# A change to a kernel

A Trainium2 kernel in raw Bass. Each change is traced through the code before it is run; then its result is given, and at the end why.

## The inputs

From the reference program:

~~~python
D_MODEL = 1024
BATCH = 1
SEQ = 512
DEPTH = 2
GRID_W = 64
CTX_LEN = 256
N_MIXERS = 2
N_HEADS = 16
HEAD_DIM = D_MODEL // N_HEADS
NA_KH = 8
NA_KW = 16
SWA_KV_HEADS = 4
SWA_GROUP = N_HEADS // SWA_KV_HEADS
SWA_WINDOW = 128
SWA_BLOCK = 128
D_FF = 4 * D_MODEL
ROPE_BASE = 10000.0
NORM_EPS = 1e-6
NEG_INF = -1e30
N_NA_LAYERS = (DEPTH + 1) // 2
N_SWA_LAYERS = DEPTH // 2
EPS = 1e-6
DA_HEADS = 8
DA_QK_DIM = 64
DA_V_DIM = 2 * DA_QK_DIM
DA_WIDTH = DA_HEADS * DA_V_DIM
Q_BLOCK = 128
ML_HEADS = 4
ML_QK_DIM = 128
ML_V_DIM = 256
ML_WIDTH = ML_HEADS * ML_V_DIM
ML_CHUNK = 128
CONV_WIDTH = 4
SG_GROUPS = 8
SG_CHUNK = 128
SG_WIDTH = 2 * D_MODEL
SG_GROUP_DIM = SG_WIDTH // SG_GROUPS
EVEN_SIZES = (
    DA_HEADS * 2 * DA_QK_DIM,
    DA_HEADS * 2 * DA_QK_DIM,
    DA_WIDTH,
    DA_WIDTH,
    2 * ML_HEADS * ML_QK_DIM,
    ML_WIDTH,
    ML_HEADS,
    ML_HEADS,
    ML_WIDTH,
    ML_WIDTH,
)
EVEN_IN = sum(EVEN_SIZES)
ODD_SIZES = (SG_WIDTH, SG_WIDTH, SG_WIDTH)
def setup_inputs(seed=0):
    out = dict(first_inputs(seed))
    for name, value in second_inputs(seed + 1).items():
        if name != "x":
            out[name + "_2"] = value
    return out
def setup_inputs(seed=0):
    import zlib
    import numpy as np
    out = dict(_drawn_inputs(seed))
    spreads = {}
    factors = {'g_mix': 8.0,
     'g_mlp': 2.837,
     'na_q_gain': 8.0,
     'na_k_gain': 8.0,
     'na_rpb': 8.0,
     'swa_q_gain': 8.0,
     'swa_k_gain': 8.0,
     'swa_sink': 8.0,
     'l0_b_igate_2': 64.0,
     'l0_conv_b_2': 28.59,
     'l0_lambda_q1_2': 18.622,
     'l0_lambda_k1_2': 3.608,
     'l0_lambda_q2_2': 3.496,
     'l0_lambda_k2_2': 200.0,
     'l1_sg_norm_g_2': 29.44,
     'l0_pre_g_2': 3.869,
     'l0_b_fgate_2': 3.567,
     'l0_da_head_g_2': 8.0,
     'l0_ml_head_g_2': 8.0,
     'l0_post_g_2': 6.79,
     'l1_pre_g_2': 4.105,
     'l1_b_spatial_2': 7.535,
     'l1_post_g_2': 7.058}
    for name, (base, spread) in spreads.items():
        noise = np.random.default_rng([zlib.crc32(name.encode()), seed]).standard_normal(out[name].shape)
        drawn = base * np.exp(spread * noise) if base else spread * noise
        out[name] = __import__('jax').numpy.asarray(drawn.astype(out[name].dtype))
    for name, factor in factors.items():
        out[name] = (out[name] * factor).astype(out[name].dtype)
    return out
~~~

## The kernel

This version passes the check below. Parts that the changes do not touch are left out, as marked.

~~~python
# ... lines 1 to 4 stand in the diff
ALU = mybir.AluOpType
ACT = mybir.ActivationFunctionType
F32 = mybir.dt.float32
F32R = mybir.dt.float32r
AX_X = mybir.AxisListType.X
P = 128
DM = 1024
KT = DM // P
LAT = 512
CTX = 256
TOK = LAT + CTX
# ... lines 16 to 25 left out
CHUNK = 2048
# ... lines 27 to 52 left out
    def __init__(self, sem):
        self.sem, self.base = sem, CREDIT
    def plan(self, before=(), body=(), rounds=0, after=()):
# ... lines 56 to 60 left out
    def at(self, name, i=None, back=0):
        before, body, after = self.parts
        if name in before:
            return self.base + before.index(name) + 1
        if name in after:
            return self.base + len(before) + len(body) * self.rounds + after.index(name) + 1
        const = self.base + len(before) + body.index(name) + 1 - back * len(body)
        return i * len(body) + const
    def so_far(self, i=None):
        before, body, _ = self.parts
# ... lines 71 to 83 left out
        before, body, _ = self.parts
# ... lines 85 to 90 left out
    def __init__(self, logs, order):
        self.logs, self.order = logs, order
        self.names = [g for g, _, _ in order]
# ... lines 94 to 106 left out
def own(eng, log, i=None):
    eng.wait_ge(log.sem, log.so_far(i))
# ... lines 109 to 121 left out
    m.raw = sb("w_raw", [P, 2, CHUNK])
# ... lines 123 to 126 left out
    m.mod = sb("mod", [P, 2, 6, KT, 2])
    m.gsc = sb("gsc", [P, 2, 2, KT, 2])
    m.misc = sb("misc", [P, 8])
    m.ada_in, m.ada_loads = [sem("ada_in0"), sem("ada_in1")], [0, 0]
    m.bank = ctx.enter_context(nc.psum_tensor("bank", [P, 8, 512], F32))
    m.lin = [m.bank[:, 2 * b:2 * b + 2, :].rearrange("p a b -> p (a b)") for b in range(4)]
# ... lines 133 to 135 left out
    m.A, m.D, m.G, m.E = (Steps(sem(x)) for x in
                          ("scalar_steps", "vector_steps", "gpsimd_steps", "tensor_steps"))
# ... lines 138 to 153 left out
def col(m, name):
    a, b = VEC[name]
    return m.vec[:, a:b]
# ... lines 157 to 162 left out
def prefetch_loop(sp, m, rounds, widths, last=0):
# ... lines 164 to 177 left out
def split_hi(act, m, const, mult, i, width=CHUNK):
# ... lines 179 to 186 left out
def split_lo(pool, m, c, s, width=CHUNK):
    pool.wait_ge(m.hi_split, m.s0 + c + 1)
    low_part(pool, m, s, width).then_inc(m.lo_split, 1)
# ... lines 190 to 211 left out
def keep_busy(pe, m, out, n):
    for _ in range(n):
        pe.matmul(out, cst(m, "ones"), m.cst[:, 0:LAT], start=True, stop=True)
def spans(tok):
    return [(0, LAT, 0)] + ([(LAT, TOK, 1)] if tok > LAT else [])
def project(pe, m, out, slot, ncols, c0, tok, width=P, ready=None):
# ... lines 218 to 243 left out
    def __init__(self, m, sq, acc, rstd):
        self.m, self.sq, self.acc, self.rstd, self.n = m, sq, acc, rstd, m.stats_used
        m.stats_used += 1
# ... lines 247 to 250 left out
    def rooted(self):
        return self.m.st_rooted.at(self.n + 1)
# ... lines 253 to 273 left out
        act.activation(self.rstd, out, ACT.Ln, bias=m.misc[:, 0:1], scale=1.0 / DM).then_inc(m.st_logged.sem)
        act.wait_ge(*m.st_logged.at(self.n + 1))
        act.activation(self.rstd, self.rstd, ACT.Exp, scale=-0.5).then_inc(m.st_rooted.sem)
# ... lines 277 to 279 left out
    sq0, sq1, acc, rstd = (m.h[:, 2 * x:2 * x + 2, LAT:TOK] for x in range(4))
# ... lines 281 to 284 left out
    def __init__(self, m, sq, acc, rstd, tok):
        self.m, self.sq, self.acc, self.rstd, self.tok = m, sq, acc, rstd, tok
    def act(self, act, second):
        m, A, D, E, tok = self.m, self.m.A, self.m.D, self.m.E, self.tok
# ... lines 289 to 300 left out
        m, D = self.m, self.m.D
# ... lines 302 to 306 left out
        A, D = self.m.A, self.m.D
# ... lines 308 to 312 left out
class Ahead:
    def __init__(self, m, first, second, slots):
        self.m, self.loads = m, (first, second)
        self.landed_in = [m.shared("ahead_in0"), m.shared("ahead_in1")]
        self.hi, self.lo = m.shared("ahead_hi"), m.shared("ahead_lo")
        for s in range(2):
            m.spent(f"ahead_in{s}", 16 * len(self.loads[s]))
        m.spent("ahead_hi", slots)
        m.spent("ahead_lo", slots)
    def width(self, s):
        return max(cols.stop for cols, *_ in self.loads[s])
    def load(self, sp, s):
        for cols, src, *part in self.loads[s]:
            dst = self.m.raw[:, s, cols]
            if len(src.shape) == 3:
                dst = dst.rearrange("p (k n) -> p k n", k=KT)
            if part:
                dst = dst[:, :, part[0]]
            sp.dma_start(dst, src).then_inc(self.landed_in[s].sem, 16)
# ... lines 332 to 337 left out
    def low_quarter(self, eng, s, x):
# ... lines 339 to 343 left out
        if x == 3:
            ins.then_inc(self.lo.sem)
    def low(self, eng, s):
        m, w = self.m, slice(0, self.width(s))
        eng.wait_ge(*self.hi.at(s + 1))
        low_part(eng, m, s, w.stop).then_inc(self.lo.sem)
def grid(tokens):
    return tokens.rearrange("p (r c) -> p r c", r=GRID_H)
# ... lines 352 to 358 stand in the diff
        self.scaled, self.high, self.low = (m.shared("norm_" + x) for x in ("scaled", "high", "low"))
        for x in ("scaled", "high", "low"):
            m.spent("norm_" + x, len(self.items))
# ... lines 362 to 366 left out
    def act(self, act, first=0, last=None):
# ... lines 368 to 375 left out
    def dve(self, dve):
        m = self.m
        def scale(n):
            k, a, b, w = self.items[n]
            if n >= len(self.tmp):
                dve.wait_ge(*self.low.at(n - len(self.tmp) + 1))
# ... lines 382 to 389 left out
        def low(n):
            k, a, b, w = self.items[n]
            dve.wait_ge(*self.high.at(n + 1))
            if self.shift is None:
                ins = dve.tensor_tensor(m.ul[:, k, a:b], self.place(n), m.uh[:, k, a:b].bitcast(F32), ALU.subtract)
            else:
# ... lines 396 to 401 stand in the diff
                scale(n + 1)
            low(n)
# ... lines 404 to 426 left out
def prologue(nc, m):
    A, D, E = m.A, m.D, m.E
# ... lines 429 to 439 left out
        norm = Norm(m, sb("n_sq", [P, 2, TOK]), sb("n_acc", [P, TOK]), m.rstd, TOK)
# ... lines 441 to 544 left out
class Modulation:
    LAST = N_ADA - 1
    def __init__(self, m, sb):
        self.m = m
        self.ring = sb("ada_ring", [P, 3, CHUNK // 2])
        self.acc = sb("ada_acc", [P, 3, 2, 2 * P])
        self.landed = [Count(m.ada_ring_in[x], 32) for x in range(3)]
        self.step = Count(m.sem("ada_steps"))
# ... lines 553 to 555 left out
    def load(self, sp, h, chunk, part):
        src = self.m.stream[chunk] if isinstance(chunk, int) else self.m.stream[bass.ds(chunk, 1)].rearrange(
            "a p w -> p (a w)")
        w = slice(part * CHUNK // 2, (part + 1) * CHUNK // 2)
        sp.dma_start(self.ring[:, h, :], src[:, w]).then_inc(self.landed[h].sem, 16)
    def done(self, halves):
        return self.step.sem, self.step.base + 8 * halves
    def rows(self, dve, h, place, part, first=0, last=4):
        m, at = self.m, self.step
# ... lines 565 to 584 left out
    def added(self, dve, out, c):
# ... lines 586 to 588 left out
    def biased(self, dve, c):
        l, s, k = mod_at(self.m, c)
        b = col(self.m, "ada_b")[:, 2 * c:2 * c + 2][:, :, None].broadcast_to([P, 2, 2])
        return dve.tensor_tensor(self.m.mod[:, l, s, k, :], self.m.mod[:, l, s, k, :], b, ALU.add)
    def columns(self, pe, out, place):
        for t in range(2):
            for x in range(2):
# ... lines 596 to 602 stand in the diff
    with ExitStack() as ctx:
# ... lines 604 to 610 stand in the diff
            after = Stats(m, (relu[:, 0, 0, :], relu[:, 0, 1, :]), relu[:, 1, 0, :], rstd)
        else:
            after = late_stats(m)
        coming = Ahead(m, first, second, 2)
        square = sb("square", [P, 2, tok])
        hid_h, hid_l = sb("hid_hi", [P, 2, 2, tok], F32R), sb("hid_lo", [P, 2, 2, tok], F32R)
        ada = Modulation(m, sb) if layer == 0 else None
# ... lines 618 to 636 left out
        else:
            D.plan(up_dve("a") + up_dve("b"), down("x", "e_") + up_dve("c") + down("y", "e_") + up_dve("d"),
                   rounds, down("v", "e_") + down("w", "e_"))
# ... lines 640 to 648 stand in the diff
                        sp.wait_ge(m.lo_split, m.s0 + i * 4 + u + 1)
                        load_chunk(sp, m, u % 2, N_ADA + m.c0 + i * 4 + u + 2, CHUNK)
# ... lines 651 to 657 left out
                    sp.wait_ge(*ada.done(1))
                    ada.load(sp, 0, 25, 1)
                    weights(2)
                    sp.wait_ge(*ada.done(2))
                    modulation(0, 0)
                    weights(3)
                    sp.wait_ge(*ada.done(3))
                    modulation(0, 1)
                    sp.wait_ge(*ada.done(4))
# ... lines 667 to 699 left out
            def _(act):
# ... lines 701 to 727 left out
                for k in range(KT):
                    act.wait_ge(D.sem, D.at(f"e_w{k}"))
                    after.square(act, k, m.h[:, k, :] if layer == 0 else quarters(m.h[:, k, 0:LAT]))
                coming.high(act, 1)
                after.root(act, m.lin[1][:, 0:tok] if layer == 0 else quarters(m.lin[1][:, 0:tok]))
            @block.gpsimd
# ... lines 734 to 739 stand in the diff
                    wait_chunk(pe, m, 0)
                    wh, wl = (w[:, 0, :].rearrange("p (k n) -> p k n", k=KT) for w in (m.wh, m.wl))
                    for a, b, w in spans(tok):
                        for k in range(KT):
                            pe.wait_ge(*norm.ready(k, w))
# ... lines 745 to 750 left out
                def modulation(i):
                    pe.wait_ge(*ada.done(i * 6 + 4))
                    ada.turn(pe, place("x", 7)[:, 0:LAT], 1)
                    ada.turn(pe, place("x", 7)[:, LAT:2 * LAT], 2).then_inc(*E.mark("ada_c"))
                def modulation_a(i):
                    pe.wait_ge(*ada.done(i * 6 + 6))
# ... lines 757 to 765 left out
                def down_(g, par, c, slot, hidden, waits):
# ... lines 767 to 771 left out
                    for n in range(KT):
                        if ada and g == "w" and n == 7:
                            pe.wait_ge(*ada.done(48))
# ... lines 775 to 780 left out
                        for a, b, _ in spans(tok):
                            for k in range(2):
                                last = mm3(pe, place(g, n)[:, a:b], wh[:, k, n * P:n * P + P],
# ... lines 784 to 790 stand in the diff
# ... lines 791 to 805 left out
                down_("w", 1, 4 * rounds + 3, 1, [("lo_d1", (z,))],
# ... lines 807 to 813 stand in the diff
# ... lines 814 to 878 left out
                else:
                    up("b", 1, None)
                    with dve.Fori(0, rounds) as i:
                        down_("x", i)
# ... lines 883 to 888 stand in the diff
                    dve.wait_ge(E.sem, E.at("ada_w"))
                    ada.added(dve, place("w", 4)[:, 0:LAT], 47).then_inc(*D.mark("ada_w"))
                    for c in (45, 46):
# ... lines 892 to 904 stand in the diff
    m.c0 += chunks
    m.s0 += chunks if splits is None else splits
    for log in (m.A, m.D, m.E, m.G):
        log.close()
class Attention:
    def __init__(self, sb, m, units, s_sb, sink=None, kn="kn", v_step="e_v"):
        self.m, self.units, self.s_sb, self.sink, self.kn, self.v_step = m, units, s_sb, sink, kn, v_step
        n = len(units)
        self.n = n
        self.per = n // len({u["head"] for u in units})
        self.e = sb("e", [P, 2, TOK])
        self.stat = sb("stat", [P, n, 8])
        a, d, e, self.order = [], [], ["s0", "s1"], []
        d += self.max_names(0) + self.max_names(1)
        a += self.exp_names(0)
        for u in range(n):
            if u + 1 < n:
                a += self.exp_names(u + 1)
            a += [f"e_pt{u}"]
            d += self.norm_names(u)
            if u + 2 < n:
                d += self.max_names(u + 2)
                e += [f"s{u + 2}"]
            e += [f"pt{u}"]
            self.order.append((f"pt{u}", (u + 1) % 2, "A"))
            if u % self.per == self.per - 1:
                hd = u // self.per
                a += [f"yh{hd}"]
                d += [f"e_y{hd}"]
                e += [f"y{hd}"]
                self.order.append((f"y{hd}", u % 2, "D"))
        self.a, self.d, self.e_names = a, d, e
# ... lines 937 to 983 left out
        m, D = self.m, self.m.D
        bank, st = m.lin[2 + u % 2], self.stat[:, u, :]
# ... lines 986 to 1011 left out
        m, D, st = self.m, self.m.D, self.stat[:, u, :]
# ... lines 1013 to 1027 left out
        m, D = self.m, self.m.D
# ... lines 1029 to 1045 left out
        bank, near = m.lin[2 + u % 2], self.near(u)
# ... lines 1047 to 1082 left out
    def __init__(self, sem, base=0):
        self.sem, self.base = sem, base
    def at(self, n):
        return self.sem, self.base + n
class Linear:
    def __init__(self, m, banks, done, free):
        self.banks, self.done, self.free = [m.bank[:, b, :] for b in banks], done, free
        self.count = len(self.banks)
    def out(self, n):
        return self.banks[n % self.count]
# ... lines 1093 to 1098 left out
def na_stage(nc, m):
    A, D, E = m.A, m.D, m.E
    QK, NEAR = 3, 4
    with ExitStack() as ctx:
# ... lines 1103 to 1108 left out
        s_sb = sb("s", [P, 2, LOC])
# ... lines 1110 to 1116 stand in the diff
        def count(name):
# ... lines 1118 to 1121 left out
        lin_done, lin_free = count("lin_done"), [count("lin_free0"), count("lin_free1")]
# ... lines 1123 to 1126 left out
        lin = Linear(m, (0, 1), lin_done, lin_free)
# ... lines 1128 to 1132 left out
        fills = [("qk", 0), ("vv", 0)]
# ... lines 1134 to 1138 left out
        projected, summed_sq = (0, 1, 3), (2, 4, 5)
        chunk_at, c = {}, 8
        for n, at in ((3, (1, 3)), (4, (7,)), (5, (9,)), (6, (12,)), (7, (14,)), (8, (17,)), (9, (19,)), (10, (22,)),
                      (11, (24,)), (12, (27,)), (13, (29,)), (14, (32, 33)), (15, (34, 36))):
# ... lines 1143 to 1149 left out
        order = [("qk", 0, x) for x in range(6)] + [("vv", 0, x) for x in range(3)]
# ... lines 1151 to 1182 left out
            return bias[:, hd, (0, 1, 1, 2)[t], :].rearrange("p (r c) -> p c r", c=GRID_W)[:, a:b, :]
# ... lines 1184 to 1190 stand in the diff
                    n, (kind, j) = fill[f], f
                    s = n % 2
                    if n >= 2:
                        sp.wait_ge(*chunk_lo.at(n - 1))
                    if kind == "qk":
                        sp.dma_start(m.raw[:, s, :], m.stream[N_ADA + 3 * j]).then_inc(chunk_in[s].sem, 16)
                    else:
                        for p in range(2):
                            c = N_ADA + 3 * (2 * j + p) + (1 if kind == "vv" else 2)
                            sp.dma_start(m.raw[:, s, p * KT * P:(p + 1) * KT * P],
                                         m.stream[c, :, 0:KT * P]).then_inc(chunk_in[s].sem, 16)
                def load_bias(i, block, done):
                    for r in range(GRID_H):
                        c, o = ((0, 6 - r) if r < 7 else (GRID_W, 0))
                        c, o = c + (0, 16, 48)[block], o * GRID_W
                        sp.dma_start(bias[r:P:GRID_H, :, block, :],
                                     m.in_bias[2 * i:2 * i + 2, c:c + 16, o:o + LAT].rearrange(
                                         "h p w -> p h w")).then_inc(done.sem, 16)
# ... lines 1209 to 1250 left out
            def _(pool):
                for n in range(1, len(fills)):
                    s = n % 2
                    pool.wait_ge(*chunk_hi.at(n + 1))
# ... lines 1255 to 1260 stand in the diff
                    n = fill[f]
# ... lines 1262 to 1280 left out
                def values(j, p):
# ... lines 1282 to 1377 left out
            def _(dve):
# ... lines 1379 to 1466 left out
                for G, (i, t) in enumerate(groups):
# ... lines 1468 to 1487 left out
                    if G in chunk_at:
# ... lines 1489 to 1492 left out
                        if c % 24 // 4 in (1, 4):
                            dve.wait_ge(*lin.read(n))
# ... lines 1495 to 1501 stand in the diff
# ... lines 1502 to 1506 left out
                def qk_first():
                    pe.wait_ge(*chunk_lo.at(fill["qk", 0] + 1))
                    wh, wl = columns(("qk", 0), 0), columns(("qk", 0), 1)
                    for k in range(KT):
                        pe.wait_ge(*norm.ready(k))
# ... lines 1512 to 1680 left out
                        scores(G + 2)
# ... lines 1682 to 1688 stand in the diff
    return after
def key_loads(m, at):
    out = []
    for g in range(KV_HEADS):
        part = slice(g % 2 * DH, g % 2 * DH + DH)
# ... lines 1694 to 1700 stand in the diff
        sb = scratch(nc, ctx, m)
# ... lines 1702 to 1707 left out
        s_sb = sb("s", [P, 2, 3 * P + 1])
# ... lines 1709 to 1715 stand in the diff
            return Count(m.sem("swa_" + name))
# ... lines 1717 to 1719 left out
        lin_done, lin_free = count("lin_done"), [count("lin_free0"), count("lin_free1")]
        squared, rstd_done = count("squared"), count("rstd")
        by_sin, by_cos, added, roped = count("by_sin"), count("by_cos"), count("added"), count("roped")
# ... lines 1723 to 1726 left out
        lin = Linear(m, (0, 1), lin_done, lin_free)
# ... lines 1728 to 1731 left out
        fills = [("q", 0), ("kk", 0), ("vv", 0), ("q", 1), ("q", 2), ("wo", 0), ("q", 3), ("wo", 1), ("wo", 2), ("wo", 3)]
# ... lines 1733 to 1741 left out
        order = [("q", 0, 0), ("q", 0, 1), ("kk", 0, 0), ("q", 0, 2), ("q", 0, 3), ("kk", 0, 1)]
# ... lines 1743 to 1779 left out
        def near(t):
            a, b = max(0, t - 1) * P, min(4, t + 2) * P
# ... lines 1782 to 1788 stand in the diff
                    n, (kind, j), s = fill[f], f, slot[f]
                    if n >= 4:
                        sp.wait_ge(*chunk_lo.at(n - 3))
                    if kind == "q":
                        sp.dma_start(m.raw[:, s, :], m.stream[PRE + 3 * j]).then_inc(chunk_in[s].sem, 16)
                    elif kind == "wo":
                        sp.dma_start(m.raw[:, s, :], m.stream[PRE + 3 * j + 2]).then_inc(chunk_in[s].sem, 16)
                    else:
                        for g in range(KV_HEADS):
# ... lines 1798 to 1803 stand in the diff
                             m.in_cst[:, CST["cos"][0]:CST["sin"][1]]).then_inc(tables_in.sem, 16)
                sp.dma_start(band[:, :], m.in_cst[:, CST["band"][0]:CST["band"][1]]).then_inc(tables_in.sem, 16)
                for f in fills[4:5]:
                    load(f)
# ... lines 1808 to 1810 left out
                for s in range(2):
                    sp.wait_ge(*chunk_lo.at(len(fills) - 3 + s))
                    load_chunk(sp, m, s, PRE + 3 * KV_HEADS + s, CHUNK)
            @block.gpsimd
            def _(pool):
                for n, f in list(enumerate(fills))[2:]:
# ... lines 1817 to 1822 stand in the diff
# ... lines 1823 to 1826 left out
                def square(f, p):
# ... lines 1828 to 1833 left out
                    act.activation(x_of(f, p), out, ACT.Copy,
                                   scale=col(m, f[0][0] + "_swa")).then_inc(lin.free[n % 2].sem)
# ... lines 1836 to 1847 left out
                def values(p):
# ... lines 1849 to 1925 left out
            def _(dve):
# ... lines 1927 to 2015 left out
                for k in range(KT):
# ... lines 2017 to 2019 left out
                    if 1 <= k < 5:
                        w = slice((k - 1) * LAT, k * LAT)
# ... lines 2022 to 2028 stand in the diff
# ... lines 2029 to 2038 left out
                def queries_first():
                    wh, wl = columns(m.wh, ("q", 0)), columns(m.wl, ("q", 0))
                    for k in range(KT):
                        pe.wait_ge(*norm.ready(k))
# ... lines 2043 to 2145 left out
                def weigh(G):
# ... lines 2147 to 2156 left out
                    for k in range(n + 2):
                        tile = a // P + k if k < n else 4 + k - n
                        for hd in range(2):
                            p = pt[:, hd, k * P:k * P + P] if k < n or w == CTX else pt[
                                :, 2, hd * CTX + (k - n) * P:hd * CTX + (k - n + 1) * P]
# ... lines 2162 to 2168 stand in the diff
                swaps(("q", 0), 0)
                keys(0, 1)
# ... lines 2171 to 2201 left out
                        scores(G + 2)
# ... lines 2203 to 2209 stand in the diff
    return after
def add_y(dve, m, buffer, n, name, i):
    dve.wait_ge(m.E.sem, m.E.at(name, i))
# ... lines 2213 to 2219 stand in the diff
    with ExitStack() as ctx:
        sb = scratch(nc, ctx, m)
# ... lines 2222 to 2225 left out
        s_sb, e, pt = sb("s", [P, 2, LAT]), sb("e", [P, 2, LAT]), sb("pt", [P, LAT])
# ... lines 2227 to 2233 stand in the diff
        chunk_in = [count("chunk_in0"), count("chunk_in1")]
        chunk_hi, chunk_lo = count("chunk_hi"), count("chunk_lo")
        causal_in = count("causal_in")
        lin_done, lin_free = count("lin_done"), [count("lin_free0"), count("lin_free1")]
# ... lines 2238 to 2241 left out
        o_gated, o_normed, y_high, y_done = count("o_gated"), count("o_normed"), count("y_high"), count("y_done")
        lin = Linear(m, (0, 1), lin_done, lin_free)
        coming = Ahead(m, *([(slice(0, CHUNK), m.stream[PRE + 3 * H + s])] for s in range(2)), 1)
# ... lines 2245 to 2248 left out
        fills = [("qk", 0), ("vv", 0)]
# ... lines 2250 to 2256 left out
        order = [("q", 0), ("k", 0), ("vv", 0, 0), ("vv", 0, 1)]
# ... lines 2258 to 2282 left out
        def banks(G):
            return m.bank[:, 2 + 2 * (G % 2):4 + 2 * (G % 2), :]
        def o_bank(i):
# ... lines 2286 to 2292 stand in the diff
                    n, (kind, j) = fill[f], f
                    s = n % 2
                    if n >= 4:
                        sp.wait_ge(*chunk_lo.at(n - 3))
                    if kind == "qk":
                        sp.dma_start(m.raw[:, s, :], m.stream[PRE + 3 * j]).then_inc(chunk_in[s].sem, 16)
                    elif kind == "wo":
                        for h in range(2):
                            sp.dma_start(m.raw[:, s, h * KT * P:(h + 1) * KT * P],
                                         m.stream[PRE + 3 * (2 * j + h) + 2, :, 0:KT * P]).then_inc(
                                chunk_in[s].sem, 16)
                    else:
                        c0 = 0 if kind == "vv" else P
                        for h in range(2):
# ... lines 2307 to 2312 stand in the diff
                for s in range(2):
                    sp.wait_ge(*chunk_lo.at(len(fills) - 3 + s))
                    coming.load(sp, s)
# ... lines 2316 to 2323 left out
            def _(act):
# ... lines 2325 to 2339 left out
                def values(j, p):
# ... lines 2341 to 2549 left out
            def _(pe):
# ... lines 2551 to 2635 left out
                def weigh(G):
# ... lines 2637 to 2643 left out
                    for b in range(t + 1):
# ... lines 2645 to 2651 stand in the diff
                scores(1)
                values(0, 1)
                for G, (i, t) in enumerate(units):
# ... lines 2655 to 2697 left out
                keep_busy(pe, m, lin.out(use["wo", H // 2 - 1, 0]), 2)
                for k in range(KT):
                    output(H // 2 - 1, k)
        for name in PER_UNIT:
            m.spent(name, len(units))
    finish_stage(m, 3 * H, 0)
    return coming
def value_loads(m, c, s):
    n = CHUNK // 2
    return [(slice(a * n, a * n + n), m.stream[c + a, :, s * n:s * n + n]) for a in range(2)]
def mlstm_stage(nc, m, loaded):
    A, D, E = m.A, m.D, m.E
    H, NC, PRE = 4, LAT // P, N_ADA + 3 * PAIRS + 32 + 3 * KV_HEADS + 32 + 24
    with ExitStack() as ctx:
        sb = scratch(nc, ctx, m)
# ... lines 2713 to 2730 left out
        em, den, rstd = sb("e_m", [P, LAT]), sb("den", [P, LAT]), sb("rstd", [P, LAT])
# ... lines 2732 to 2742 left out
        lin_done, lin_free = m.shared("lin_done"), [m.shared(f"lin_free{n}") for n in range(8)]
        squared, rstd_done, z_exp, y_done, y_high = (m.shared(n) for n in ("squared", "rooted", "z_act", "y_done", "y_high"))
# ... lines 2745 to 2749 left out
        lin = Linear(m, range(8), lin_done, lin_free)
        post = late_stats(m)
        coming = Ahead(m, *(value_loads(m, PRE + 5 * H, s) for s in range(2)), 2)
# ... lines 2753 to 2758 left out
        fills = [("qk", 0), ("v", 0)]
# ... lines 2760 to 2764 left out
        order = [("q", 0), ("k", 0), ("gates",), ("v", 0, 0), ("v", 0, 1)]
# ... lines 2766 to 2782 left out
        def used(n):
# ... lines 2784 to 2790 stand in the diff
                sp.dma_start(mask_t[:, :], m.in_cst[:, CST["causal_t"][0]:CST["causal_t"][1]]).then_inc(
                    gates_in.sem, 16)
                sp.dma_start(starts, m.in_cst[0:H, CST["starts"][0]:CST["starts"][1]]).then_inc(gates_in.sem, 16)
                for n, (kind, i) in enumerate(fills):
                    if n >= 2:
                        if n >= 3:
                            sp.wait_ge(*lower(n - 2))
                        sp.dma_start(m.raw[:, n % 2, :], m.stream[PRE + 5 * i + part[kind]]).then_inc(
                            chunk_in[n % 2].sem, 16)
                for s in range(2):
                    sp.wait_ge(*lower(len(fills) - 2 + s))
                    coming.load(sp, s)
# ... lines 2803 to 2810 left out
            def _(act):
# ... lines 2812 to 2884 left out
                def high_y(i):
                    act.wait_ge(*y_normed.at(i + 1))
                    if i >= 2:
                        act.wait_ge(*used(fill["wo", i - 2]))
                    act.activation(yh[i % 2], hm4, ACT.Copy).then_inc(y_high.sem)
                act.wait_ge(*loaded.landed(1))
                high(1)
                act.wait_ge(*gates_in.at(48))
                act.activation(wg_h, hm4, ACT.Copy).then_inc(*A.mark("wg_h"))
# ... lines 2894 to 2899 left out
                act.activation(gf, lin.out(n)[32:32 + H, :], ACT.Identity, bias=col(m, "b_f")[0:H, :]).then_inc(
# ... lines 2901 to 3193 left out
            def _(pe):
# ... lines 3195 to 3293 left out
                def project_out(i, tiles=range(KT)):
                    pe.wait_ge(*lower(fill["wo", i]))
                    pe.wait_ge(*y_done.at(i + 1))
                    wh, wl = columns(m.wh, "wo", i), columns(m.wl, "wo", i)
                    for k in tiles:
                        n, c = use["wo", i, k], slice(k * P, k * P + P)
                        pe.wait_ge(*lin.before(n))
                        for a in range(2):
                            r = slice(2 * a, 2 * a + 2)
                            ins = mm3(pe, lin.out(n), wh[:, a, c], wl[:, a, c], yh[i % 2][:, r, :], yl[i % 2][:, r, :], a == 0,
                                      a == 1)
                        ins.then_inc(lin_done.sem)
                project_half("qk", 0, 0, ("q", 0))
                project_half("qk", 0, 1, ("k", 0))
                gates()
                values(0, 0)
                values(0, 1)
# ... lines 3311 to 3356 left out
def odd_stage(nc, m, post0, first_fills, out):
    NC, G, GD, PRE = LAT // P, 8, 256, N_ADA + 3 * PAIRS + 32 + 3 * KV_HEADS + 32 + 24 + 20
    with ExitStack() as ctx:
# ... lines 3360 to 3362 left out
        rstd = sb("rstd", [P, LAT])
# ... lines 3364 to 3376 left out
        lin_done, lin_free = m.shared("lin_done"), [m.shared(f"lin_free{n}") for n in range(8)]
        squared, rooted, z_act, y_done, y_high = (m.shared(n) for n in ("squared", "rooted", "z_act", "y_done", "y_high"))
# ... lines 3379 to 3382 left out
        lin = Linear(m, range(8), lin_done, lin_free)
        fills = [("v", x) for x in range(G)]
# ... lines 3385 to 3389 left out
        order = [("v", 0, c) for c in range(NC)] + [("sum",), ("columns",)]
# ... lines 3391 to 3401 left out
        def landed(n):
# ... lines 3403 to 3409 stand in the diff
                sp.dma_start(bsp[:, :], m.in_bsp).then_inc(small_in.sem, 16)
                sp.dma_start(keep[:, :], m.in_cst[:, CST["keep"][0]:CST["keep"][1]]).then_inc(small_in.sem, 16)
                for n in range(2, len(fills)):
                    kind, i = fills[n]
                    if n == 3:
                        sp.wait_ge(*first_fills.lo.at(2))
                    if n >= 4:
                        sp.wait_ge(*lower(n - 2))
# ... lines 3418 to 3420 left out
                    else:
                        sp.dma_start(m.raw[:, n % 2, :], m.stream[PRE + index[kind](i)]).then_inc(
# ... lines 3423 to 3596 left out
                def low(i):
                    dve.wait_ge(*y_high.at(i + 1))
                    dve.tensor_tensor(yl[i % 2], y4, yh[i % 2].bitcast(F32), ALU.subtract).then_inc(y_low.sem)
# ... lines 3600 to 3728 left out
def program(nc, ins, out):
    with ExitStack() as ctx:
        m = allocate(nc, ctx)
        m.ctx = ctx
        m.stream, m.in_vec, m.in_cst, m.in_h, m.in_bias, m.in_bsp, m.in_wsp, m.in_gate = ins
        with ExitStack() as first:
            m.rstd = first.enter_context(nc.sbuf_tensor("rstd_first", [P, TOK], F32))
            m.cc = first.enter_context(nc.sbuf_tensor("silu_c", [P, KT, 32], F32))
# ... lines 3737 to 3751 stand in the diff
    w = np.concatenate([w[:, a:b] for a, b in ranges], axis=1)
# ... lines 3753 to 3757 left out
    for layer in range(2):
# ... lines 3759 to 3834 left out
    first = (p % 32) < 16
# ... lines 3836 to 3866 left out
    for at, cols in ((0, w[:, 0:4]), (32, w[:, 4:8])):
# ... lines 3868 to 3887 left out
~~~

## The check

Each version is built for the chip and then run in the instruction-level simulator with its race detector on. The run must end, and the outputs must be finite and agree with the reference within bounds. A version can fail by a data race, a semaphore race, a deadlock, NaN or inf, wrong values, a read of memory that it has not written, or a refusal by the build. The simulator fills memory that was never written with NaN and refuses most reads of bytes that still belong to an earlier tile.

## Change 1, to the kernel above

~~~diff
--- before.py
+++ after.py
@@ -1,4 +1,4 @@
-from contextlib import ExitStack
+from contextlib import ExitStack, nullcontext
 import numpy as np
 import concourse.bass as bass
 from concourse import mybir
@@ -352,7 +352,8 @@
 def columns_as_rows(tokens):
     return tokens.rearrange("p (c r) -> p r c", r=GRID_H)
 class Apply:
-    def __init__(self, m, rstd, tok, gain, shift, tmp, by_columns=False):
+    def __init__(self, m, before, rstd, tok, gain, shift, tmp, by_columns=False):
+        self.before = before
         self.m, self.rstd, self.gain, self.shift, self.tmp = m, rstd, gain, shift, tmp
         self.by_columns = by_columns
         self.items = [(k, a, b, w) for a, b, w in spans(tok) for k in range(KT)]
@@ -396,6 +397,8 @@
                 ins = dve.scalar_tensor_tensor(out=m.ul[:, k, a:b], in0=self.place(n), scalar=self.shift(k, w),
                                                in1=m.uh[:, k, a:b].bitcast(F32), op0=ALU.add, op1=ALU.subtract)
             ins.then_inc(self.low.sem)
+        if self.before:
+            dve.wait_ge(*self.before.rooted())
         scale(0)
         for n in range(len(self.items)):
             if n + 1 < len(self.items):
@@ -596,7 +599,8 @@
                 ins = pe.matmul(out[:, 2 * t + x:2 * t + x + 1], self.acc[:, place, x, t * P:t * P + P],
                                 cst(self.m, "ones")[:, 0:1], start=True, stop=True)
         return ins
-def mlp_stage(nc, m, layer, tok, rstd, first, second):
+def mlp_stage(nc, m, layer, tok, before, first, second):
+    rstd = before.rstd
     A, D, E = m.A, m.D, m.E
     blocks = F_MLP // 256
     rounds = blocks // 2 - 1
@@ -604,7 +608,7 @@
         sb = scratch(nc, ctx, m)
         relu = sb("relu", [P, 2, 2, tok])
         flat = relu[:, :, :, :].rearrange("p a t n -> p (a t n)")
-        norm = Apply(m, rstd, tok, lambda k, w: m.gsc[:, layer, 1, k, w:w + 1],
+        norm = Apply(m, before, rstd, tok, lambda k, w: m.gsc[:, layer, 1, k, w:w + 1],
                      lambda k, w: m.mod[:, layer, 3, k, w:w + 1],
                      [flat[:, n * LAT:(n + 1) * LAT] for n in range(4 * tok // LAT)])
         if layer == 0:
@@ -640,9 +644,10 @@
             E.plan(up_pe("a") + up_pe("b"), down("x") + up_pe("c") + down("y") + up_pe("d"), rounds,
                    down("v") + down("w"))
         m.G.plan()
-        with nc.Block() as block:
+        with nullcontext(m.block) as block:
             @block.sync
             def _(sp):
+                sp.wait_ge(*before.rooted())
                 if ada:
                     def weights(u, i=0):
                         sp.wait_ge(m.hi_split, m.s0 + i * 4 + u + 1)
@@ -734,6 +739,7 @@
             def _(pool):
                 split_lo_loop(pool, m, 8, [CHUNK] * 4, last=True)
                 after.add(pool)
+                coming.low(pool, 1)
             @block.tensor
             def _(pe):
                 def up_first():
@@ -784,7 +790,6 @@
                                            wl[:, k, n * P:n * P + P], hid_h[:, par, k, a:b],
                                            hid_l[:, par, k, a:b], k == 0, k == 1)
                         last.then_inc(*E.mark(f"{g}{n}"))
-                keep_busy(pe, m, m.lin[0][:, 0:LAT], 2)
                 up_first()
                 up("b", 1, 1, None, lambda t: [])
                 with pe.Fori(0, rounds) as i:
@@ -807,7 +812,7 @@
                       lambda n: [(D, f"e_v{n + 4}", ())] if n < 4 else [(D, f"e_w{n - 4}", ())])
                 after.sum(pe, [(m.lin[1][:, a:b], (lambda t, a=a, b=b: t[:, a:b]) if layer == 0 else (lambda t: t))
                                for a, b, _ in spans(tok)])
-                keep_busy(pe, m, m.lin[3][:, 0:LAT], 2)
+                keep_busy(pe, m, m.lin[3][:, 0:LAT], 4)
             @block.vector
             def _(dve):
                 def up(g, par, i, between=None):
@@ -883,6 +888,13 @@
                         up("c", 0, i)
                         down_("y", i)
                         up("d", 1, i)
+                if ada:
+                    own(dve, D)
+                    for l in (1, 4):
+                        n = KT * (2 + l // 4)
+                        dve.scalar_tensor_tensor(out=m.gsc[:, 1, l // 4, :, :], in0=m.mod[:, 1, l, :, :], scalar=1.0,
+                                                 in1=col(m, "g_rms")[:, n:n + KT][:, :, None].broadcast_to([P, KT, 2]),
+                                                 op0=ALU.add, op1=ALU.mult)
                 down_("v", None)
                 down_("w", None)
                 if ada:
@@ -892,13 +904,6 @@
                         mod_add(dve, m, place("w", 4)[:, LAT + 4 * (c - 45):LAT + 4 * (c - 44)], c)
                     own(dve, D)
                     ada.biased(dve, 47).then_inc(*D.mark("bias_w"))
-                    own(dve, D)
-                    for l in (1, 4):
-                        n = KT * (2 + l // 4)
-                        dve.scalar_tensor_tensor(out=m.gsc[:, 1, l // 4, :, :], in0=m.mod[:, 1, l, :, :], scalar=1.0,
-                                                 in1=col(m, "g_rms")[:, n:n + KT][:, :, None].broadcast_to([P, KT, 2]),
-                                                 op0=ALU.add, op1=ALU.mult)
-                coming.low(dve, 1)
     finish_stage(m, 32)
     return after
 def finish_stage(m, chunks, splits=None):
@@ -1110,7 +1115,7 @@
         e = sb("e", [P, 2, LOC + CTX])
         pt = sb("pt", [P, 2, LOC + CTX])
         stat = sb("stat", [P, 2, 16])
-        norm = Apply(m, m.rstd, TOK, lambda k, w: m.gsc[:, 0, 0, k, w:w + 1],
+        norm = Apply(m, None, m.rstd, TOK, lambda k, w: m.gsc[:, 0, 0, k, w:w + 1],
                      lambda k, w: m.mod[:, 0, 0, k, w:w + 1],
                      [pt[:, 0, :], pt[:, 1, :], s_sb[:, :, :].rearrange("p h n -> p (h n)")], by_columns=True)
         after = Stats(m, (qkn[:, 0, 0, :], qkn[:, 0, 1, :]), qkn[:, 1, 0, :], m.rstd[:, :])
@@ -1184,7 +1189,7 @@
         def by_columns(x):
             return x.rearrange("p (c r) -> p c r", r=GRID_H)
         ada_landed = {}
-        with nc.Block() as block:
+        with nullcontext(m.block) as block:
             @block.sync
             def _(sp):
                 def load(f):
@@ -1255,6 +1260,7 @@
                     low_part(pool, m, s).then_inc(chunk_lo.sem)
                 split_lo(pool, m, 0, 0)
                 after.add(pool)
+                split_lo(pool, m, 1, 1)
             @block.scalar
             def _(act):
                 def high(f):
@@ -1495,7 +1501,6 @@
                             mod_gain(dve, m, c)
                 for x in range(4):
                     gated(3, x)
-                split_lo(dve, m, 1, 1)
             @block.tensor
             def _(pe):
                 def columns(f, n):
@@ -1682,7 +1687,7 @@
                 for x in range(4):
                     output(3, x)
                 after.sum(pe, [(m.lin[1][:, a:b], lambda t, a=a, b=b: t[:, a:b]) for a, b, _ in spans(TOK)])
-                keep_busy(pe, m, m.bank[:, 4, :], 2)
+                keep_busy(pe, m, m.bank[:, 4, :], 4)
         for name in PER_UNIT:
             m.spent(name, len(groups))
     finish_stage(m, 3 * PAIRS, 0)
@@ -1694,7 +1699,7 @@
         src = m.stream[at + 3 * g + 1, :, 0:KT * P].rearrange("p (k n) -> p k n", k=KT)[:, :, part]
         out.append((slice(g // 2 * KT * P, (g // 2 + 1) * KT * P), src, part))
     return out
-def swa_stage(nc, m, rstd_u):
+def swa_stage(nc, m, before):
     A, D, E = m.A, m.D, m.E
     TILES, PRE = 4, N_ADA + 3 * PAIRS + 32
     with ExitStack() as ctx:
@@ -1709,7 +1714,7 @@
         e = sb("e", [P, 2, 3 * P + 1 + CTX])
         pt = sb("pt", [P, 3, LAT])
         stat = sb("stat", [P, 2, 16])
-        norm = Apply(m, rstd_u, TOK, lambda k, w: m.gsc[:, 1, 0, k, w:w + 1],
+        norm = Apply(m, before, before.rstd, TOK, lambda k, w: m.gsc[:, 1, 0, k, w:w + 1],
                      lambda k, w: m.mod[:, 1, 0, k, w:w + 1], [pt[:, n, :] for n in range(3)] + [e[:, n, 0:LAT] for n in range(2)])
         after = late_stats(m)
         def count(name):
@@ -1782,7 +1787,7 @@
             return a, b, b - a, a - (t - 1) * P
         def context_scores(s, t, hd):
             return s[:, hd, CTX:LAT] if near(t)[2] == CTX else s[:, 2, hd * CTX:hd * CTX + CTX]
-        with nc.Block() as block:
+        with nullcontext(m.block) as block:
             @block.sync
             def _(sp):
                 def load(f):
@@ -1798,6 +1803,7 @@
                             sp.dma_start(m.raw[:, s, g * KT * DH:(g + 1) * KT * DH],
                                          m.stream[PRE + 3 * g + 1, :, KT * P:KT * (P + DH)]).then_inc(
                                 chunk_in[s].sem, 16)
+                sp.wait_ge(*before.rooted())
                 load(fills[2])
                 load(fills[3])
                 sp.dma_start(table[:, :, :].rearrange("p a n -> p (a n)"),
@@ -1817,6 +1823,7 @@
                     pool.wait_ge(*chunk_hi.at(n - 1))
                     low_part(pool, m, slot[f]).then_inc(chunk_lo.sem)
                 after.add(pool)
+                split_lo(pool, m, 1, 1)
             @block.scalar
             def _(act):
                 def high(f):
@@ -2022,7 +2029,6 @@
                         ins = dve.tensor_tensor(m.wl[:, 0, w], m.raw[:, 0, w], m.wh[:, 0, w].bitcast(F32), ALU.subtract)
                     if k == 4:
                         ins.then_inc(m.lo_split, 1)
-                split_lo(dve, m, 1, 1)
             @block.tensor
             def _(pe):
                 def columns(w, f):
@@ -2162,7 +2168,6 @@
                             ins = pe.matmul(s[half(hd), 2, 0:P], v[:, tile, g * DH:g * DH + DH], p, start=(k == 0),
                                             stop=(k == n + 1))
                     ins.then_inc(weighed.sem)
-                keep_busy(pe, m, lin.out(0), 2)
                 queries_first()
                 keys(0, 0)
                 sums(("q", 0), 0)
@@ -2203,7 +2208,7 @@
                 for k in range(KT):
                     output(3, k)
                 after.sum(pe, [(m.bank[:, 2, :], lambda t: t)])
-                keep_busy(pe, m, m.bank[:, 3, :], 2)
+                keep_busy(pe, m, m.bank[:, 3, :], 4)
         for name in PER_UNIT:
             m.spent(name, len(units))
     finish_stage(m, 3 * KV_HEADS, 0)
@@ -2213,7 +2218,7 @@
     own(dve, m.D, i)
     dve.tensor_tensor(m.y[:, n, :], m.lin[buffer][:, 0:LAT], m.y[:, n, :],
                       ALU.add).then_inc(*m.D.mark(f"e_{name}"))
-def diff_stage(nc, m, rstd_u):
+def diff_stage(nc, m, before):
     A, D, E = m.A, m.D, m.E
     H, TILES, PRE = 8, 4, N_ADA + 3 * PAIRS + 32 + 3 * KV_HEADS + 32
     m.y = m.ctx.enter_context(nc.sbuf_tensor("y_sum", [P, KT, LAT], F32))
@@ -2227,7 +2232,7 @@
         stat = sb("stat", [P, 2, 8])
         o, sq = sb("o", [P, LAT]), sb("sq", [P, LAT])
         yh, yl = sb("y_hi", [P, 4, LAT], F32R), sb("y_lo", [P, 4, LAT], F32R)
-        norm = Apply(m, rstd_u, LAT, lambda k, w: col(m, "pre0")[:, k:k + 1], None,
+        norm = Apply(m, before, before.rstd, LAT, lambda k, w: col(m, "pre0")[:, k:k + 1], None,
                      [t[:, n, :] for t in (z, gate) for n in range(2)])
         def count(name):
             return Count(m.sem("diff_" + name))
@@ -2286,7 +2291,7 @@
             return m.bank[:, 6 + i % 2, :]
         def half(c):
             return slice(DH * c, DH * c + DH)
-        with nc.Block() as block:
+        with nullcontext(m.block) as block:
             @block.sync
             def _(sp):
                 def load(f):
@@ -2307,6 +2312,7 @@
                             src = m.stream[PRE + 3 * (2 * j + h) + 1].rearrange("p (k n) -> p k n", k=KT)
                             dst = m.raw[:, s, h * KT * P:(h + 1) * KT * P].rearrange("p (k n) -> p k n", k=KT)
                             sp.dma_start(dst, src[:, :, c0:c0 + P]).then_inc(chunk_in[s].sem, 16)
+                sp.wait_ge(*before.rooted())
                 sp.dma_start(causal[:, :], m.in_cst[:, CST["causal"][0]:CST["causal"][1]]).then_inc(causal_in.sem, 16)
                 for f in fills[2:]:
                     load(f)
@@ -2645,7 +2651,6 @@
                         ins = pe.matmul(o_bank(i)[:, t * P:t * P + P], v[:, i // 2 % 2, b, i % 2 * P:i % 2 * P + P],
                                         pt[:, b * P:b * P + P], start=(b == 0), stop=(b == t))
                     ins.then_inc(weighed.sem)
-                keep_busy(pe, m, lin.out(0), 2)
                 project_first()
                 values(0, 0)
                 scores(0)
@@ -2784,7 +2789,7 @@
             return lin_done.at(last_use[fills[n][0]](fills[n][1]) + 1)
         def lower(n):
             return chunk_lo.at(n)
-        with nc.Block() as block:
+        with nullcontext(m.block) as block:
             @block.sync
             def _(sp):
                 sp.dma_start(hm[:, :, :].rearrange("p a n -> p (a n)"), m.in_gate).then_inc(gates_in.sem, 16)
@@ -3403,7 +3408,7 @@
             return chunk_in[n % 2].at(16 * sum(2 if fills[x][0] == "v" else 1 for x in range(2 + n % 2, n + 1, 2)))
         def lower(n):
             return chunk_lo.at(n - 1)
-        with nc.Block() as block:
+        with nullcontext(m.block) as block:
             @block.sync
             def _(sp):
                 sp.dma_start(wm[:, :, :], m.in_wsp.rearrange("g s t -> s g t")).then_inc(small_in.sem, 16)
@@ -3737,15 +3742,16 @@
             m.part = first.enter_context(nc.sbuf_tensor("mod_part", [P, 2 * P], F32))
             m.sel = first.enter_context(nc.sbuf_tensor("mod_sel", [P, 2], F32))
             prologue(nc, m)
+            m.block = ctx.enter_context(nc.Block())
             stats = na_stage(nc, m)
             at = N_ADA + 3 * PAIRS + 32
-            stats = mlp_stage(nc, m, 0, TOK, stats.rstd, [(slice(0, CHUNK), m.stream[at])], key_loads(m, at))
-            stats = swa_stage(nc, m, stats.rstd)
+            stats = mlp_stage(nc, m, 0, TOK, stats, [(slice(0, CHUNK), m.stream[at])], key_loads(m, at))
+            stats = swa_stage(nc, m, stats)
         at += 3 * KV_HEADS + 32
         values = [(slice(h * KT * P, (h + 1) * KT * P),
                    m.stream[at + 3 * h + 1].rearrange("p (k n) -> p k n", k=KT)[:, :, 0:P]) for h in range(2)]
-        stats = mlp_stage(nc, m, 1, LAT, stats.rstd, [(slice(0, CHUNK), m.stream[at])], values)
-        loaded = diff_stage(nc, m, stats.rstd)
+        stats = mlp_stage(nc, m, 1, LAT, stats, [(slice(0, CHUNK), m.stream[at])], values)
+        loaded = diff_stage(nc, m, stats)
         post0, first_fills = mlstm_stage(nc, m, loaded)
         odd_stage(nc, m, post0, first_fills, out)
 def columns(w, ranges):
~~~

### Trace

1. Hunks in diff order.
- Import: adds `nullcontext`.
- `Apply`: gains `before`. The DVE waits `before.rooted()` ahead of `scale(0)`.
- `mlp_stage`: takes the stats object. Its block becomes `nullcontext(m.block)`, and SP waits `before.rooted()` first.
- `mlp_stage`, Pool: gains `coming.low(pool, 1)` after `after.add(pool)`. This touches `m.raw[:, 1]`, `m.wl` slot 1 and `ahead_lo`. The DVE loses the same call.
- `mlp_stage`, PE: one `keep_busy` at the start goes, and the one at the end grows from 2 to 4.
- `mlp_stage`, DVE: the `gsc` computation moves ahead of `down_("v")`.
- `na_stage`: `before` is None, the block is shared, `split_lo(…, 1, 1)` moves from DVE to Pool, and the tail `keep_busy` is 4.
- `swa_stage`: `before`, SP wait on `rooted`, shared block, `split_lo` on Pool, `keep_busy` changes.
- `diff_stage`: `before`, SP wait on `rooted`, shared block, no first `keep_busy`.
- `mlstm_stage` and `odd_stage`: only the block line changes.
- `program`: one `nc.Block()` is opened after the prologue and stats objects are passed on.

2. What joined the stages before? Each stage had its own `with nc.Block()`, and the stages reuse scratch memory, `m.raw` and the banks without a wait on every engine. Here, with one block, an order from stage N to stage N+1 between different engines exists only through semaphores. Whether `nc.Block` accepts a second function for the same engine is not printed. The forecast does not lean on it.

3. The moved `gsc` write. It reads `mod[:, 1, 1]` and `mod[:, 1, 4]`. `mod` has 2·6·8 = 96 column pairs, and `biased` handles two k per chunk, so there are 48 chunks. In linear order, layer 1 s=4 starts at (6+4)·8 = 80 pairs, which are chunks 40 to 43. The chunks still to come, 45, 46 and 47, are pairs 90 to 95, s=5. `mod_at` is left out, so linear order is assumed. `own(dve, D)` stands in front. The readers are the DVE in `swa_stage`, later on the same queue and behind `before.rooted()`. That wait follows ACT's squares, which wait on `e_w7`, a later DVE step. This closes.

4. What does `rooted` prove? In `mlp_stage` ACT runs: `for k`: wait `e_w{k}`, square; then `coming.high(act, 1)`; then `after.root(act, …)`. The root needs PE's `after.sum`, and the sum needs Pool's `after.add(pool)`. So `rooted` covers DVE up to `e_w7`, ACT's high of slot 1, Pool up to the end of its add, and PE up to its sum. It does not cover anything Pool does after the add.

5. Pool's new call comes after the add:
`after.add(pool)`
`coming.low(pool, 1)`.
`Ahead.low` waits `self.hi.at(2)`, then runs `low_part(eng, m, 1, w.stop)` and increments `ahead_lo`. By analogy with the printed DVE form, `m.wl = m.raw - m.wh`, it reads `m.raw[:, 1, 0:width]`. Two increments of `ahead_lo` come from different engines if slot 0 stays on the DVE. The slot 1 increment follows `hi.at(2)`, which follows `e_w7`. Slot 0's low lines are not all printed, but a DVE low ahead of `e_w7` would be ordered. No fault is shown there.

6. Who next writes `m.raw[:, 1]`, and behind what? In `diff_stage`, SP runs `sp.wait_ge(*before.rooted())`, the causal DMA, then `for f in fills[2:]: load(f)`. In `load`, `s = n % 2` and the only guard is `if n >= 4: sp.wait_ge(*chunk_lo.at(n - 3))`.
- n=2: s=0, no wait.
- n=3: s=1, no wait. The kinds all DMA into `m.raw[:, 1, …]`.
- n=4: waits `chunk_lo` ≥ base+1.
So the n=3 DMA writes raw slot 1 with only `rooted` behind it.

7. Is there another edge from Pool's `coming.low` to that DMA? SP's own queue in layer 1's MLP loaded slot 1 before the low, so it gives none. `rooted` needs Pool's add only (step 4). The DVE's wait is also `rooted`, and SP does not wait on the DVE. PE may wait on `ahead_lo` later, but SP does not wait on PE before n=3. Nothing orders Pool's read of `m.raw[:, 1]` against the DMA's write. In the old code the DVE's low lay inside the closed block. The timing is also close: Pool starts its low when ACT's high of slot 1 is done, about when ACT starts the root, and a two-input Pool pass over 2048 columns at about 2.6 cycles per element takes over 4 µs (the Trainium skill, GPSIMD Engine Reference). A Ln and an Exp over 512 columns take less. A detector that follows semaphore edges reports it either way.

8. The same crossing comes earlier, at MLP 0 into `swa_stage`. SP waits `before.rooted()`, then `load(fills[2])` and `load(fills[3])`, both below `n >= 4`. The `slot` table is left out, but n=4 waits for the first Pool low (fill 2) and n=5 for the second (fill 3), so those two fills take the two halves of `m.raw`. One lands in slot 1 while Pool may still be in `coming.low(pool, 1)`, whose `key_loads` width is KV_HEADS//2 · 1024 = 2048 columns. It is the same unordered pair.

9. The crossing from `na_stage` into MLP 0. Pool's `split_lo(pool, m, 1, 1)` reads raw slot 1. The printed SP `weights` waits `hi_split`; its next lines are left out, so nothing is concluded. The crossing from `swa_stage` into MLP 1 has `sp.wait_ge(m.lo_split, m.s0 + i * 4 + u + 1)` before a load, which covers the slot.

10. `mlstm_stage` and `odd_stage` received no wait. SP's first instruction in `mlstm_stage` is `sp.dma_start(hm…, m.in_gate)`. SP's last wait in `diff_stage` is `chunk_lo.at(len(fills) - 2)`, which is before PE's last `output(H // 2 - 1, k)` reads `yh` and `yl`. `hm` is in scratch memory, as the buffers of `diff_stage` were. Whether its bytes meet a live buffer depends on `scratch`, which is left out. In `odd_stage` the `wm` DMA stands the same way. These are probable further races.

11. Deadlock? The SP waits on `rooted` depend on the previous stage's engines, whose loads SP issued before. Pool's low waits on ACT's high, which waits on DVE steps. There is no cycle. The removed `keep_busy` calls carried no increments.

12. Weighing. The build, the space and the operands give no sign of refusal. The first fault met is the `swa_stage` load into `m.raw` slot 1 against Pool's `coming.low` of MLP 0. It is missing an edge on every schedule, and it recurs in `diff_stage`. The likely scratch overlap at `mlstm_stage` comes after it. The forecast is a data race on `m.raw`.

Verdict before the run: it fails with a data race (chance of passing: 9 in 100).

### Result

The version failed with a data race.

~~~text
RaceCondition: Single-core race (core 0)
WRITE(w_raw) without proper synchronization with prior op READ(w_raw) which is Pool instruction #208, but this WRITE is only synchronized with Pool instructions through #207. The current op is SDMA packets on HWDGE queue of SP (qSPDynamicHW) engines 0,1,2,3,4,5,6,7,8,9,10,11,12,13,14,15 (#333 on engine 0).
Prior Instruction I-5891 :  PL TensorTensor wait:S[late_ahead_hi]>=2 out=[dt.float32r@w_lo_set+2048:[[4096, 128], [1, 512]]] in=[dt.float32@w_raw_set+2048:[[4096, 128], [1, 512]], dt.float32@w_hi_set+2048:[[4096, 128], [1, 512]]] op=AluOpType.subtract 
Current Instruction I-8499 :  SP DMACopy out=[dt.float32@w_raw_set+2048:[[4096, 128], [1, 2048]]] in=[dt.float32@stream_set+28049408:[[2048, 128], [1, 2048]]] queue=qSPDynamicHW mode=Copy oob_is_err=True cce_op=AluOpType.bypass single_packet=False ant_dge_precooked=True  update:S[swa_chunk_in1]+=16
~~~

## Trying a fix

Step 8 found it: Pool #208 (I-5891) reads `w_raw`+2048; SP's I-8499, counted on `swa_chunk_in1`, knows only #207. `ahead_lo` supplies the edge. Step 6's twin needs it, as likely does PE. By the printed SP lines, fill 2 of `mlstm_stage` and `odd_stage` is unguarded: rejoin there.

~~~diff
--- before.py
+++ after.py
@@ -1805,4 +1805,5 @@
                                 chunk_in[s].sem, 16)
                 sp.wait_ge(*before.rooted())
+                sp.wait_ge(*m.shared("ahead_lo").at(0))
                 load(fills[2])
                 load(fills[3])
@@ -2169,4 +2170,5 @@
                                             stop=(k == n + 1))
                     ins.then_inc(weighed.sem)
+                pe.wait_ge(*m.shared("ahead_lo").at(0))
                 queries_first()
                 keys(0, 0)
@@ -2314,4 +2316,5 @@
                             sp.dma_start(dst, src[:, :, c0:c0 + P]).then_inc(chunk_in[s].sem, 16)
                 sp.wait_ge(*before.rooted())
+                sp.wait_ge(*coming.lo.at(0))
                 sp.dma_start(causal[:, :], m.in_cst[:, CST["causal"][0]:CST["causal"][1]]).then_inc(causal_in.sem, 16)
                 for f in fills[2:]:
@@ -2652,4 +2655,5 @@
                                         pt[:, b * P:b * P + P], start=(b == 0), stop=(b == t))
                     ins.then_inc(weighed.sem)
+                pe.wait_ge(*coming.lo.at(0))
                 project_first()
                 values(0, 0)
@@ -3743,5 +3747,6 @@
             m.sel = first.enter_context(nc.sbuf_tensor("mod_sel", [P, 2], F32))
             prologue(nc, m)
-            m.block = ctx.enter_context(nc.Block())
+            joined = ctx.enter_context(ExitStack())
+            m.block = joined.enter_context(nc.Block())
             stats = na_stage(nc, m)
             at = N_ADA + 3 * PAIRS + 32
@@ -3753,5 +3758,9 @@
         stats = mlp_stage(nc, m, 1, LAT, stats, [(slice(0, CHUNK), m.stream[at])], values)
         loaded = diff_stage(nc, m, stats)
+        joined.close()
+        m.block = joined.enter_context(nc.Block())
         post0, first_fills = mlstm_stage(nc, m, loaded)
+        joined.close()
+        m.block = joined.enter_context(nc.Block())
         odd_stage(nc, m, post0, first_fills, out)
 def columns(w, ranges):
~~~

Both low passes of each MLP stage now precede the next stage's weight loads and PE's first projection. In `swa_stage` the spent base should be 2; in `diff_stage`, `coming.lo` keeps the base from before its own increment, 4. Closing the block restores the joins at the two stages that received no wait. The risks are a wrong base, since `shared` is left out, and another unordered crossing among the five stages still sharing one block. Chance of passing: 66 in 100.

The patched version passed the check.

The pass bears out the `ahead_lo` edge in `swa_stage`. It does not prove the waits in `diff_stage` and on PE or the rejoins one by one; the PE waits and the bases were guesses at left-out lines. The patch cures the race with more order than needed: slot-0 work also waits for slot 1's low pass. It gives up the shared block at `mlstm_stage` and `odd_stage`. It was not run on a chip.

## Why change 1 failed

The rule comes from code and message: a semaphore orders only what precedes the steps it stands for. Before change 1, each stage closed its own `nc.Block()`, which protected this load although it had no wait.

The values on a chip could be wrong: the Trainium skill's architecture page calls unsynchronised access to the same memory a real hazard. If the DMA lands before Pool reads, `m.wl` gets new values minus the old high part.

The trace in hindsight. The forecast was right. Step 8 decided it, building on steps 4 to 7. Step 3 names too few readers: `gsc[:, 1, 0]` is read in `swa_stage`, but `gsc[:, 1, 1]` is read by the DVE in layer 1's `mlp_stage`. That is later on the same queue, behind the same wait, so its conclusion stands.

The result bears out step 8's inference about the left-out `slot` table, that one of the two fills lands in slot 1, and step 4's limit of `rooted`. Step 3 rested on the left-out `mod_at`, step 5 guessed at slot 0's low, and step 7's comparison of durations was an estimate. Step 9 is false about its second crossing: the printed `sp.wait_ge(m.lo_split, m.s0 + i * 4 + u + 1)` stands in `weights`, under `if ada:`, so it belongs to MLP 0, the crossing that the step left open. The loads of MLP 1 are in left-out lines, so the trace shows nothing that covers the crossing from `swa_stage`.

The patched version orders the `diff_stage` load of steps 6 and 7 and puts block joins at the two places that step 10 doubts; whether those places raced was not run alone. The joins also cover the n=2 loads into `m.raw` slot 0 there, which the trace did not examine; in `odd_stage` the lines around that load are partly left out, so that it was unguarded is inferred. Step 7 left PE's reads of Pool's low part open; the patched version makes PE wait before `queries_first()` and `project_first()`.

To carry over. When separate per-stage blocks are merged into one, list for each buffer the last access on each engine and check that the next stage's first conflicting access, by a DMA or by an engine, is ordered after it, directly or through other waits. Here the slot-1 loads that `n >= 4` exempts in `swa_stage` and `diff_stage` were not.
